# A change to a kernel

A Trainium2 kernel in Tile. Each change is traced through the code before it is run; then its result is given, and at the end why.

## The inputs

From the reference program:

~~~python
D_MODEL = 2048
BATCH = 1
SEQ = 256
DEPTH = 1
N_MIXERS = 3
N_HEADS = 16
HEAD_DIM = D_MODEL // N_HEADS
D_FF = 4 * D_MODEL
CONV_WIDTH = 31
MOBA_BLOCK = 256
MOBA_TOPK = 3
MOBA_Q_CHUNK = 16
FOX_Q_BLOCK = 128
NORM_EPS = 1e-6
NEG_INF = -1e30
LAYER_MIXERS = tuple(i % N_MIXERS for i in range(DEPTH))
N_CONV = LAYER_MIXERS.count(0)
N_MOBA = LAYER_MIXERS.count(1)
N_FOX = LAYER_MIXERS.count(2)
HEAD_DIM_2 = 128
N_HEADS_A = D_MODEL // 256
N_KV_A = max(1, N_HEADS_A // 4)
N_HEADS_B = D_MODEL // 256
GRID_W = 64
NA_ROWS = 8
NA_COLS = 16
Q_BLOCK = 128
ROPE_THETA = 10000.0
ROPE_AXIS_DIM = HEAD_DIM_2 // 2
D_FF_2 = -(-(8 * D_MODEL) // (3 * 256)) * 256
IN_SPLITS = (
    N_HEADS_A * HEAD_DIM_2,
    N_KV_A * HEAD_DIM_2,
    N_KV_A * HEAD_DIM_2,
    N_HEADS_B * HEAD_DIM_2,
    N_HEADS_B * HEAD_DIM_2,
    N_HEADS_B * HEAD_DIM_2,
    D_MODEL,
    D_MODEL,
)
D_IN = sum(IN_SPLITS)
_drawn_inputs = setup_inputs
def setup_inputs(seed=0):
    out = dict(first_inputs(seed))
    for name, value in second_inputs(seed + 1).items():
        if name != "x":
            out[name + "_2"] = value
    return out
def setup_inputs(seed=0):
    import zlib
    import numpy as np
    out = dict(_drawn_inputs(seed))
    spreads = {}
    factors = {'norm1_g': 4.596,
     'norm2_g': 3.33,
     'conv_b_in': 4.764,
     'conv_ln_g': 4.229,
     'conv_ln_b': 4.739,
     'conv_b_out': 2.927,
     'b_ada_2': 5.749,
     'norm1_w_2': 8.0,
     'q_norm_w_2': 8.0,
     'k_norm_w_2': 8.0,
     'nat_rpb_2': 51.242,
     'norm2_w_2': 6.909,
     'conv_dw_b': 3.667}
    for name, (base, spread) in spreads.items():
        noise = np.random.default_rng([zlib.crc32(name.encode()), seed]).standard_normal(out[name].shape)
        drawn = base * np.exp(spread * noise) if base else spread * noise
        out[name] = jnp.asarray(drawn.astype(out[name].dtype))
    for name, factor in factors.items():
        out[name] = (out[name] * factor).astype(out[name].dtype)
    return out
~~~

## The kernel

This version passes the check below.

~~~python
import math
from contextlib import ExitStack
import numpy as np
import concourse.bass as bass
import concourse.tile as tile
from concourse import mybir
F32 = mybir.dt.float32
F32R = mybir.dt.float32r
AF = mybir.ActivationFunctionType
ALU = mybir.AluOpType
AX = mybir.AxisListType
P = 128
D = 2048
KB = D // P
S = 256
HD = 128
GRID_W = 64
NA_ROWS = 8
NA_COLS = 16
CONV_W = 31
D_FF = 8192
D_FF2 = 5632
EPS = 1e-6
SCALE = HD ** -0.5
FF_GROUPS = (16, 14, 14)
AHEAD = 1
CONV_PACE = 1.1
QKV_ORDER = [8, 9, 10, 11, *range(8)] + [b + i for i in range(8) for b in (12, 20, 28)]
_VEC = [
    ("c", 16), ("c_2", 16), ("norm1_g", 16), ("norm2_g", 16), ("mod_b", 96),
    ("conv_b_in", 32), ("conv_dw_b", 16), ("conv_ln_g", 16), ("conv_ln_b", 16),
    ("conv_b_out", 16), ("norm1_w_2", 16), ("norm2_w_2", 16), ("b_ada_2", 96),
    ("final_w_2", 16), ("q_norm_w_2", 1), ("k_norm_w_2", 1), ("conv_dw_w", 16 * CONV_W),
]
VOFF = {}
_o = 0
for _n, _w in _VEC:
    VOFF[_n] = _o
    _o += _w
NVEC = _o
C_COS, C_SIN, C_ROT, C_FLIP, C_ID, C_MASK, NCONST = 0, 256, 512, 640, 768, 896, 960
class Builder:
    def __init__(self, ctx, tc, a):
        self.tc, self.nc, self.a = tc, tc.nc, a
        pool = lambda n, b, **k: ctx.enter_context(tc.tile_pool(name=n, bufs=b, **k))
        self.big = pool("big", 1)
        self.wp = pool("wp", 4)
        self.sp = pool("sp", 4)
        self.tp = pool("tp", 8)
        self.ps = pool("ps", 5, space=bass.MemoryType.PSUM)
        self.n = 0
        self.jobs = []
        self.rate = self.due = 0.0
        self.stages = []
        self.plan, self.ahead = self.weights(), []
    def nm(self, s):
        self.n += 1
        return f"{s}_{self.n}"
    def t1(self, w=S):
        return self.tp.tile([P, w], F32, tag="t1", name=self.nm("t1"))
    def t2(self):
        return self.tp.tile([P, 2, S], F32, tag="t2", bufs=2, name=self.nm("t2"))
    def small(self, w=16):
        return self.tp.tile([P, w], F32, tag="sm", bufs=4, name=self.nm("sm"))
    def keep(self, shape, name):
        return self.big.tile(shape, F32, tag=name, name=name)
    def mmps(self):
        return self.ps.tile([P, 2 * S], F32, tag="mm", name=self.nm("mm"))
    def aux(self):
        return self.ps.tile([P, 2 * S], F32, tag="aux", bufs=3, name=self.nm("aux"))
    def vec(self, name, i=0, n=1):
        o = VOFF[name] + i
        return self.vecs[:, o:o + n]
    def split(self, hi, lo, src):
        self.nc.scalar.copy(hi, src)
        self.nc.vector.tensor_tensor(out=lo, in0=src, in1=hi, op=ALU.subtract)
    def weights(self):
        a = self.a
        out = []
        for j in range(16):
            out += [(a["conv_in"][16 + j], 16, False), (a["conv_in"][j], 16)]
        out += [(a["conv_out"][j], 16) for j in range(16)]
        for g in range(4):
            out += [(a["w1"][g * 16 + j], 16) for j in range(16)]
            out += [(a["w2"][j][:, g * D:(g + 1) * D], 16) for j in range(16)]
        out += [(a["win"][b], 16) for b in QKV_ORDER]
        out += [(a["win"][b], 16) for b in (36, 52)]
        for j in range(16):
            if j < 15:
                out += [(a["win"][b + j + 1], 16) for b in (36, 52)]
            out.append((a["oab"][j], 16))
        out += [(a["wout"][j], 16) for j in range(16)]
        f0 = 0
        for n in FF_GROUPS:
            out += [((a["wg"] if j % 2 == 0 else a["wu"])[f0 + j // 2], 16) for j in range(2 * n)]
            out += [(a["wd"][j][:, f0 * P:(f0 + n) * P], n) for j in range(16)]
            f0 += n
        return out
    def take(self):
        while self.plan and len(self.ahead) <= AHEAD:
            self.ahead.append(self.load_w(*self.plan.pop(0)))
        return self.ahead.pop(0)
    def load_w(self, src, nk=16, parted=True):
        w = self.wp.tile([P, nk, P], F32, tag="wf", name=self.nm("wf"))
        self.nc.sync.dma_start(out=w, in_=src.rearrange("p (k c) -> p k c", c=P))
        if not parted:
            return w
        parts = []
        for k0 in range(0, nk, 8):
            n = min(8, nk - k0)
            wh = self.sp.tile([P, n, P], F32R, tag="wh", name=self.nm("wh"))
            wl = self.sp.tile([P, n, P], F32R, tag="wl", name=self.nm("wl"))
            self.split(wh, wl, w[:, k0:k0 + n, :])
            parts.append((wh, wl))
        return parts
    def mm(self, ps, w, k, x, first, last):
        wh, wl = w[k // 8]
        h, l = wh[:, k % 8, :], wl[:, k % 8, :]
        full = x.rearrange("p a t -> p (a t)")
        def main():
            self.nc.tensor.matmul(ps, lhsT=h, rhs=full, start=first, stop=last, skip_group_check=True)
        def corr():
            self.nc.tensor.matmul(ps[:, :S], lhsT=l, rhs=x[:, 0, :], start=False, stop=False, skip_group_check=True)
        if last:
            corr()
            main()
        else:
            main()
            corr()
    def mm_group(self, ws, x, ks, xs=None):
        xs = xs or ks
        pss = [self.mmps() for _ in ws]
        for i, (k, kx) in enumerate(zip(ks, xs)):
            for ps, w in zip(pss, ws):
                self.mm(ps, w, k, x[:, kx], i == 0, i == len(ks) - 1)
        return pss
    def linear(self, n, x, nk, evict, step=None, lead=3):
        j = 0
        while j < n:
            g = lead if j == 0 else 1
            g = min(g, n - j)
            ws = [self.take() for i in range(g)]
            pss = self.mm_group(ws, x, list(range(nk)))
            for i in range(g):
                evict(j + i, pss[i])
                if step:
                    step()
            j += g
    def total(self, ps, bias=None, out=None):
        nc = self.nc
        tb = self.t1()
        s = self.t1() if out is None else out
        if bias is None:
            nc.scalar.copy(tb, ps[:, S:])
        else:
            nc.scalar.activation(tb, ps[:, S:], AF.Identity, bias=bias)
        nc.vector.tensor_tensor(out=s, in0=ps[:, :S], in1=tb, op=ALU.add)
        return s
    def mod_part(self, src, part, cvec, bias, out):
        nc = self.nc
        H = D // 2
        red = self.small()
        for half in range(2):
            acc = self.wp.tile([P, H], F32, tag="acc", bufs=1, name=self.nm("acc"))
            c0 = part * D + half * H
            for k in range(0, KB, 2):
                w = self.wp.tile([P, 2, H], F32, tag="wf", name=self.nm("wm"))
                nc.sync.dma_start(out=w, in_=src[k * P:(k + 2) * P, c0:c0 + H].rearrange("(k p) c -> p k c", p=P))
                for i in range(2):
                    if k + i == 0:
                        nc.vector.tensor_scalar_mul(acc, w[:, 0], cvec[:, 0:1])
                    else:
                        nc.vector.scalar_tensor_tensor(out=acc, in0=w[:, i], scalar=cvec[:, k + i:k + i + 1], in1=acc,
                                                       op0=ALU.mult, op1=ALU.add)
                yield
            for g in range(2):
                tr = self.aux()
                for j in range(4):
                    nc.tensor.transpose(tr[:, j * P:(j + 1) * P], acc[:, (4 * g + j) * P:(4 * g + j + 1) * P],
                                        self.ident)
                nc.vector.tensor_reduce(out=red[:, 8 * half + 4 * g:8 * half + 4 * g + 4],
                                        in_=tr.rearrange("p (j k) -> p j k", k=P), op=ALU.add, axis=AX.X)
        nc.vector.tensor_add(out=out, in0=red, in1=bias)
        yield
    def mod_part_pe(self, src, part, cpad, bias, out):
        nc = self.nc
        row = self.aux()
        for k in range(KB):
            w = self.wp.tile([P, D], F32, tag="wf", name=self.nm("wm"))
            nc.sync.dma_start(out=w, in_=src[k * P:(k + 1) * P, part * D:(part + 1) * D])
            for j in range(4):
                nc.tensor.matmul(row[32 * j:32 * j + 32, :], lhsT=cpad[:, k], rhs=w[:, j * 512:(j + 1) * 512],
                                 start=(k == 0), stop=(k == KB - 1), skip_group_check=True)
            yield
        rows = self.t2().rearrange("p a t -> p (a t)")
        nc.scalar.copy(rows, row)
        tr = self.aux()
        for b in range(4):
            nc.tensor.transpose(tr[:, b * P:(b + 1) * P], rows[:, b * P:(b + 1) * P], self.ident)
        nc.vector.tensor_tensor(out=out.rearrange("p (j b) -> p j b", j=4),
                                in0=tr.rearrange("p (b j c) -> p j b c", b=4, j=4)[:, :, :, 0],
                                in1=bias.rearrange("p (j b) -> p j b", j=4), op=ALU.add)
        yield
    def run(self, gen):
        for _ in gen:
            pass
    def pace(self, rate):
        self.rate = rate
    def step(self, n=None):
        self.due += self.rate if n is None else n
        while self.due >= 1 and self.jobs:
            self.due -= 1
            while self.jobs:
                try:
                    next(self.jobs[0])
                    break
                except StopIteration:
                    self.jobs.pop(0)
        if not self.jobs:
            self.due = 0.0
    def flush(self):
        while self.jobs:
            self.step(1)
    def advance(self):
        for g in list(self.stages):
            try:
                next(g)
            except StopIteration:
                self.stages.remove(g)
    def rstd(self, ps, out=None):
        nc = self.nc
        v, y, t = self.t1(), self.t1(), self.t1()
        nc.scalar.activation(y, ps, AF.Sqrt, bias=self.eps)
        nc.vector.tensor_scalar_add(v, ps, EPS)
        nc.vector.reciprocal(y, y)
        nc.vector.tensor_tensor(out=t, in0=y, in1=y, op=ALU.mult)
        nc.vector.scalar_tensor_tensor(out=t, in0=t, scalar=-0.5, in1=v, op0=ALU.mult, op1=ALU.mult)
        r = self.t1() if out is None else out
        nc.vector.scalar_tensor_tensor(out=r, in0=t, scalar=1.5, in1=y, op0=ALU.add, op1=ALU.mult)
        return r
    def warm_sqrt(self, src):
        d = self.small(1)
        self.nc.scalar.activation(d, src, AF.Sqrt, scale=0.0, bias=self.eps)
    def sq_into(self, ps, src, first, last, ones=None):
        sq = self.t1()
        self.nc.scalar.activation(sq, src, AF.Square)
        self.nc.tensor.matmul(ps, lhsT=self.ones_d if ones is None else ones, rhs=sq, start=first, stop=last)
    def norm_to(self, dst, ps, a, b):
        nc = self.nc
        r = self.rstd(ps)
        for kb in range(KB):
            h = self.t1()
            nc.vector.tensor_tensor(out=h, in0=self.x[:, kb], in1=r, op=ALU.mult)
            h2 = self.t1()
            nc.scalar.activation(h2, h, AF.Identity, scale=a[:, kb:kb + 1], bias=b[:, kb:kb + 1])
            self.split(dst[:, kb, 0], dst[:, kb, 1], h2)
    def gain(self, name, sc, g):
        t = self.keep([P, 16], name)
        self.nc.vector.scalar_tensor_tensor(out=t, in0=sc, scalar=1.0, in1=g, op0=ALU.add, op1=ALU.mult)
        return t
    def actHL(self, tag):
        return self.big.tile([P, KB, 2, S], F32R, tag=tag, name=self.nm(tag))
    def head_norm_rope(self, q, w):
        nc = self.nc
        ps = self.aux()
        self.sq_into(ps[:, :S], q, True, True, ones=self.ones_h)
        r = self.rstd(ps[:, :S])
        nc.vector.scalar_tensor_tensor(out=q, in0=q, scalar=w, in1=r, op0=ALU.mult, op1=ALU.mult)
        yield
        yield
        rot = self.aux()
        nc.tensor.matmul(rot[:, :S], lhsT=self.rot, rhs=q, start=True, stop=True)
        ta, tb = self.t1(), self.t1()
        nc.vector.tensor_tensor(out=ta, in0=q, in1=self.cos, op=ALU.mult)
        nc.vector.tensor_tensor(out=tb, in0=rot[:, :S], in1=self.sin, op=ALU.mult)
        nc.vector.tensor_tensor(out=q, in0=ta, in1=tb, op=ALU.add)
    def tokens_first(self, v, out):
        nc = self.nc
        tr = self.aux()
        for kb in range(2):
            nc.tensor.transpose(tr[:, kb * P:(kb + 1) * P], v[:, kb * P:(kb + 1) * P], self.ident)
        nc.scalar.copy(out, tr[:, :S])
    def attend(self, q, k, v, dst, bias=None):
        nc = self.nc
        sc = self.aux()
        for b in range(2):
            nc.tensor.matmul(sc[:, b * S:(b + 1) * S], lhsT=q[:, b * P:(b + 1) * P], rhs=k,
                             start=(b == 0), stop=(b == 1), skip_group_check=True)
        p = self.t2()
        m, l = self.small(2), self.small(2)
        if bias is None:
            src = sc.rearrange("p (b k) -> p b k", b=2)
            scale = SCALE
        else:
            src = p
            scale = 1.0
            for b in range(2):
                nc.vector.scalar_tensor_tensor(out=p[:, b], in0=sc[:, b * S:(b + 1) * S], scalar=SCALE, in1=bias[b],
                                               op0=ALU.mult, op1=ALU.add)
        nc.vector.tensor_reduce(out=m, in_=src, op=ALU.max, axis=AX.X)
        nc.vector.tensor_scalar_mul(m, m, -scale)
        for b in range(2):
            nc.scalar.activation(p[:, b], src[:, b], AF.Exp, scale=scale, bias=m[:, b:b + 1],
                                 accum_out=l[:, b:b + 1])
        nc.vector.reciprocal(l, l)
        for b in range(2):
            nc.vector.tensor_scalar_mul(p[:, b], p[:, b], l[:, b:b + 1])
        yield
        yield
        tr = self.aux()
        for kb in range(2):
            for b in range(2):
                nc.tensor.transpose(tr[:, kb * S + b * P:kb * S + (b + 1) * P], p[:, b, kb * P:(kb + 1) * P], self.ident)
        pt = self.t2()
        nc.scalar.copy(pt.rearrange("p a t -> p (a t)"), tr)
        yield
        o = self.aux()
        for kb in range(2):
            nc.tensor.matmul(o[:, :S], lhsT=v[:, kb * P:(kb + 1) * P], rhs=pt[:, kb], start=(kb == 0), stop=(kb == 1))
        self.split(dst[:, 0], dst[:, 1], o[:, :S])
    def build(self):
        nc, a = self.nc, self.a
        vecs = self.vecs = self.keep([P, NVEC], "vecs")
        nc.sync.dma_start(out=vecs, in_=a["vecs"])
        const = self.keep([P, NCONST], "const")
        nc.sync.dma_start(out=const, in_=a["const"])
        self.cos, self.sin = const[:, C_COS:C_COS + S], const[:, C_SIN:C_SIN + S]
        self.rot, self.flip = const[:, C_ROT:C_ROT + P], const[:, C_FLIP:C_FLIP + P]
        self.ident = const[:, C_ID:C_ID + P]
        mask = const[:, C_MASK:C_MASK + GRID_W]
        self.ones_d = self.keep([P, P], "ones_d")
        nc.vector.memset(self.ones_d, 1.0 / D)
        self.eps = self.keep([P, 1], "eps")
        nc.vector.memset(self.eps, EPS)
        self.ones_h = self.keep([P, P], "ones_h")
        nc.vector.memset(self.ones_h, 1.0 / HD)
        x = self.x = self.keep([P, KB, S], "x")
        nc.sync.dma_start(out=x, in_=a["xT"].rearrange("p (k t) -> p k t", t=S))
        sc = self.keep([P, 32], "silu_c")
        nc.scalar.activation(sc, vecs[:, 0:32], AF.Silu)
        mods = self.keep([P, 192], "mods")
        mod = lambda b, i: mods[:, b * 96 + i * 16:b * 96 + (i + 1) * 16]
        co = self.big.tile([P, KB * S + KB * 32], F32, tag="m", name="co")
        cpad = co[:, KB * S:].rearrange("p (k c) -> p k c", c=32)
        co = co[:, :KB * S].rearrange("p (k t) -> p k t", t=S)
        nc.vector.memset(cpad, 0.0)
        nc.vector.tensor_copy(cpad[:, :, 0:1], sc[:, 0:16].unsqueeze(2))
        def mod_job_pe(i):
            return self.mod_part_pe(a["mod_w"], i, cpad, self.vec("mod_b", i * 16, 16), mod(0, i))
        def mod_job(b, i):
            return self.mod_part(a["mod_w"] if b == 0 else a["w_ada"], i, sc[:, b * 16:(b + 1) * 16],
                                 self.vec("mod_b" if b == 0 else "b_ada_2", i * 16, 16), mod(b, i))
        SH1, SC1, G1, SH2, SC2, G2 = range(6)
        st = self.aux()
        for kb in range(KB):
            self.sq_into(st[:, :S], x[:, kb], kb == 0, kb == KB - 1)
        xn = self.big.tile([P, KB, S], F32, tag="uHL", name="xn")
        r = self.rstd(st[:, :S])
        for kb in range(KB):
            nc.vector.tensor_tensor(out=xn[:, kb], in0=x[:, kb], in1=r, op=ALU.mult)
        self.run(mod_job_pe(SC1))
        self.run(mod_job_pe(SH1))
        a1 = self.gain("a1", mod(0, SC1), self.vec("norm1_g", 0, 16))
        h = self.actHL("hHL")
        for kb in range(KB):
            nc.scalar.activation(xn[:, kb], xn[:, kb], AF.Identity, scale=a1[:, kb:kb + 1],
                                 bias=mod(0, SH1)[:, kb:kb + 1])
            self.split(h[:, kb, 0], h[:, kb, 1], xn[:, kb])
        self.jobs = [mod_job_pe(G1), mod_job_pe(SC2), mod_job_pe(SH2)]
        self.pace(CONV_PACE)
        mean = self.aux()
        def conv_block(i, u):
            dst = co[:, i]
            w = lambda j: self.vec("conv_dw_w", i * CONV_W + j)
            nc.vector.tensor_scalar(out=dst, in0=u, scalar1=w(CONV_W - 1), scalar2=self.vec("conv_dw_b", i),
                                    op0=ALU.mult, op1=ALU.add)
            for j in range(CONV_W - 2, -1, -1):
                s = CONV_W - 1 - j
                nc.vector.scalar_tensor_tensor(out=dst[:, s:], in0=u[:, :S - s], scalar=w(j), in1=dst[:, s:],
                                               op0=ALU.mult, op1=ALU.add)
            nc.tensor.matmul(mean[:, :S], lhsT=self.ones_d, rhs=dst, start=(i == 0), stop=(i == KB - 1))
        for i in range(KB):
            w = self.take()
            ps = self.mmps()
            for k in range(KB):
                nc.tensor.matmul(ps[:, :S], lhsT=w[:, k], rhs=xn[:, k], start=(k == 0), stop=(k == KB - 1))
            sg = self.t1()
            nc.scalar.activation(sg, ps[:, :S], AF.Sigmoid, bias=self.vec("conv_b_in", i + 16))
            self.step()
            ps = self.mm_group([self.take()], h, list(range(KB)))[0]
            s = self.total(ps, bias=self.vec("conv_b_in", i))
            u = self.tp.tile([P, S], F32, tag="u", bufs=2, name=self.nm("u"))
            nc.vector.tensor_tensor(out=u, in0=s, in1=sg, op=ALU.mult)
            self.step()
            conv_block(i, u)
        self.warm_sqrt(sg[:, 0:1])
        mu = self.t1()
        nc.scalar.copy(mu, mean[:, :S])
        var = self.aux()
        for kb in range(KB):
            nc.vector.tensor_tensor(out=co[:, kb], in0=co[:, kb], in1=mu, op=ALU.subtract)
            self.sq_into(var[:, :S], co[:, kb], kb == 0, kb == KB - 1)
        r = self.rstd(var[:, :S])
        self.flush()
        s = self.actHL("uHL")
        for kb in range(KB):
            nc.vector.tensor_tensor(out=co[:, kb], in0=co[:, kb], in1=r, op=ALU.mult)
            t = self.t1()
            nc.scalar.activation(t, co[:, kb], AF.Silu, scale=self.vec("conv_ln_g", kb),
                                 bias=self.vec("conv_ln_b", kb))
            self.split(s[:, kb, 0], s[:, kb, 1], t)
        def residual(j, ps, g, bias=None, stat=None):
            t = self.total(ps, bias)
            nc.vector.scalar_tensor_tensor(out=x[:, j], in0=t, scalar=g[:, j:j + 1], in1=x[:, j],
                                           op0=ALU.mult, op1=ALU.add)
            if stat is not None:
                self.sq_into(stat, x[:, j], j == 0, j == KB - 1)
        g1 = self.keep([P, 16], "g1")
        nc.vector.tensor_scalar_add(g1, mod(0, G1), 1.0)
        st = self.aux()
        self.linear(16, s, KB,
                    lambda j, ps: residual(j, ps, g1, self.vec("conv_b_out", j), st[:, :S]))
        a2 = self.gain("a2", mod(0, SC2), self.vec("norm2_g", 0, 16))
        h = self.actHL("hHL")
        self.norm_to(h, st[:, :S], a2, mod(0, SH2))
        self.jobs = [mod_job(0, G2)] + [mod_job(1, i) for i in (SC1, SH1, G1)]
        self.pace(17 / 16)
        g2 = self.keep([P, 16], "g2")
        st = self.aux()
        for g in range(4):
            u = self.actHL("uHL")
            def ev_up(j, ps, u=u):
                t, r, v = self.total(ps), self.t1(), self.t1()
                nc.scalar.activation(r, t, AF.Relu)
                nc.scalar.activation(v, r, AF.Square)
                self.split(u[:, j, 0], u[:, j, 1], v)
            self.linear(16, h, KB, ev_up, step=self.step,
                        lead=3 if g == 0 else 1)
            if g == 0:
                self.pace(0.47)
                nc.vector.tensor_scalar_add(g2, mod(0, G2), 1.0)
            last = g == 3
            self.linear(16, u, KB,
                        lambda j, ps, last=last: residual(j, ps, g2, None, st[:, :S] if last else None),
                        step=self.step, lead=1)
        self.flush()
        a3 = self.gain("a3", mod(1, SC1), self.vec("norm1_w_2", 0, 16))
        h = self.actHL("hHL")
        self.norm_to(h, st[:, :S], a3, mod(1, SH1))
        NB = 8 * 6 * GRID_W
        att = self.big.tile([P, NB + 19 * S], F32, tag="m", name="att")
        bias = att[:, :NB].rearrange("p (h i c) -> p h i c", h=8, i=6)
        rows = att[:, NB:].rearrange("p (n t) -> p n t", t=S)
        kv, qg, vr = rows[:, 0:4], rows[:, 4:12], rows[:, 16:19]
        qk = rows[:, 12:16].rearrange("p (i n) t -> p i n t", n=2)
        rpb = a["rpb"]
        def build_bias():
            for hh in range(8):
                raw = self.t2().rearrange("p a t -> p (a t)")[:, :6 * GRID_W]
                for rl in range(2):
                    src = bass.AP(tensor=rpb.tensor, offset=(hh * 15 + 5 - rl) * 127, ap=[[1, 64], [127, 6], [1, 64]])
                    nc.sync.dma_start(out=raw[rl * 64:(rl + 1) * 64].rearrange("p (i c) -> p i c", i=6), in_=src)
                yield
                ps = self.aux()
                nc.tensor.matmul(ps[:, :6 * GRID_W], lhsT=self.flip, rhs=raw, start=True, stop=True)
                nc.vector.tensor_tensor(out=bias[:, hh], in0=ps[:, :6 * GRID_W].rearrange("p (i c) -> p i c", i=6),
                                        in1=mask.unsqueeze(1).to_broadcast([P, 6, GRID_W]), op=ALU.add)
        y = self.actHL("uHL")
        self.stages = [build_bias()]
        def value(t, out):
            self.tokens_first(t, out)
            yield
        def gqa(i):
            yield from self.attend(qg[:, i], kv[:, i // 4], kv[:, 2 + i // 4], y[:, i])
        def nat(t, i):
            v = vr[:, i % 3]
            self.tokens_first(t, v)
            bb = bias[:, i].rearrange("p i c -> p (i c)")
            yield from self.attend(qk[:, i % 2, 0], qk[:, i % 2, 1], v, y[:, 8 + i],
                                   bias=(bb[:, 2 * GRID_W:6 * GRID_W], bb[:, :4 * GRID_W]))
        def ev_qkv(j, ps):
            blk = QKV_ORDER[j]
            new = None
            if blk < 10:
                t = qg[:, blk] if blk < 8 else kv[:, blk - 8]
                self.total(ps, out=t)
                new = self.head_norm_rope(t, self.vec("q_norm_w_2" if blk < 8 else "k_norm_w_2"))
            elif blk < 12:
                new = value(self.total(ps), kv[:, blk - 8])
            elif blk < 28:
                n, i = (blk - 12) // 8, (blk - 12) % 8
                self.total(ps, out=qk[:, i % 2, n])
                if n:
                    new = gqa(i)
            else:
                new = nat(self.total(ps), blk - 28)
            self.advance()
            if new is not None:
                self.stages.append(new)
        self.jobs = [mod_job(1, SC2), mod_job(1, SH2)]
        self.pace(0.4)
        self.linear(len(QKV_ORDER), h, KB, ev_qkv, step=self.step)
        m = self.actHL("m")
        def gates(j):
            out = []
            for b in (36 + j, 52 + j):
                g = self.t1()
                nc.scalar.activation(g, self.total(self.mm_group([self.take()], h, list(range(16)))[0]),
                                     AF.Tanh, scale=0.5)
                out.append(g)
                self.advance()
            return out
        nxt = gates(0)
        for j in range(16):
            sa, sb = nxt
            if j < 15:
                nxt = gates(j + 1)
            while self.stages:
                self.advance()
            w = self.take()
            oa = self.total(self.mm_group([w], y, list(range(8)))[0])
            nc.vector.scalar_tensor_tensor(out=sa, in0=sa, scalar=1.0, in1=oa, op0=ALU.add, op1=ALU.mult)
            ob = self.total(self.mm_group([w], y, list(range(8, 16)))[0])
            nc.vector.scalar_tensor_tensor(out=sb, in0=sb, scalar=1.0, in1=ob, op0=ALU.add, op1=ALU.mult)
            nc.vector.tensor_tensor(out=sa, in0=sa, in1=sb, op=ALU.add)
            nc.scalar.mul(m[:, j, 0], sa, 0.5)
            nc.vector.scalar_tensor_tensor(out=m[:, j, 1], in0=sa, scalar=0.5, in1=m[:, j, 0],
                                           op0=ALU.mult, op1=ALU.subtract)
            self.step(1.2)
        self.flush()
        self.warm_sqrt(sb[:, 0:1])
        st = self.aux()
        self.linear(16, m, KB,
                    lambda j, ps: residual(j, ps, mod(1, G1), None, st[:, :S]), lead=1)
        a4 = self.gain("a4", mod(1, SC2), self.vec("norm2_w_2", 0, 16))
        h = self.actHL("hHL")
        self.norm_to(h, st[:, :S], a4, mod(1, SH2))
        self.jobs = [mod_job(1, G2)]
        self.pace(0.6)
        st = self.aux()
        f0 = 0
        for gi, n in enumerate(FF_GROUPS):
            u = self.actHL("uHL")
            tmp = {}
            def ev_ff(j, ps, u=u, tmp=tmp):
                t = self.total(ps)
                if j % 2 == 0:
                    g = self.t1()
                    nc.scalar.activation(g, t, AF.Silu)
                    tmp[j] = g
                else:
                    g = tmp.pop(j - 1)
                    v = self.t1()
                    nc.vector.tensor_tensor(out=v, in0=t, in1=g, op=ALU.mult)
                    self.split(u[:, j // 2, 0], u[:, j // 2, 1], v)
            self.linear(2 * n, h, KB, ev_ff,
                        step=self.step, lead=3 if gi == 0 else 1)
            last = gi == 2
            if last:
                self.warm_sqrt(u[:, n - 1, 0, 0:1])
            self.linear(16, u, n,
                        lambda j, ps, last=last: residual(j, ps, mod(1, G2), None, st[:, :S] if last else None),
                        lead=1)
            f0 += n
        r = self.rstd(st[:, :S])
        out = a["out"].rearrange("p (k t) -> p k t", t=S)
        for kb in range(KB):
            nc.vector.scalar_tensor_tensor(out=x[:, kb], in0=x[:, kb], scalar=self.vec("final_w_2", kb), in1=r,
                                           op0=ALU.mult, op1=ALU.mult)
            if kb % 4 == 3:
                nc.sync.dma_start(out=out[:, kb - 3:kb + 1], in_=x[:, kb - 3:kb + 1])
def _constants():
    f = np.float32
    t = np.arange(S)
    inv = (f(10000.0) ** (-np.arange(0, 64, 2, dtype=f) / f(64))).astype(f)
    ang = np.concatenate([(t // GRID_W).astype(f)[:, None] * inv, (t % GRID_W).astype(f)[:, None] * inv], axis=1)
    c = np.zeros((P, NCONST), f)
    c[:, C_COS:C_COS + S] = np.repeat(np.cos(ang).T, 2, axis=0)
    c[:, C_SIN:C_SIN + S] = np.repeat(np.sin(ang).T, 2, axis=0)
    for i in range(HD // 2):
        c[2 * i + 1, C_ROT + 2 * i] = -1.0
        c[2 * i, C_ROT + 2 * i + 1] = 1.0
    for r in range(2):
        for i in range(GRID_W):
            c[r * GRID_W + GRID_W - 1 - i, C_FLIP + r * GRID_W + i] = 1.0
    c[:, C_ID:C_ID + P] = np.eye(P, dtype=f)
    col = np.arange(P) % GRID_W
    cs = np.clip(col - NA_COLS // 2, 0, GRID_W - NA_COLS)[:, None]
    kc = np.arange(GRID_W)[None]
    c[:, C_MASK:C_MASK + GRID_W] = np.where((kc >= cs) & (kc < cs + NA_COLS), 0.0, -1e30)
    return c
def _blocks(w):
    k, n = w.shape
    return np.ascontiguousarray(w.reshape(k // P, P, n // P, P).transpose(2, 1, 0, 3)).reshape(n // P, P, k)
def _layout(i):
    i = {k: np.asarray(v) for k, v in i.items()}
    cols = []
    for name, w in _VEC:
        v = i[name]
        if name == "conv_dw_w":
            v = v[0].reshape(CONV_W, KB, P).transpose(2, 1, 0).reshape(P, -1)
        else:
            v = v.reshape(w, P).T
        cols.append(v)
    return {
        "vecs": np.ascontiguousarray(np.concatenate(cols, axis=1)),
        "const": _constants(),
        "xT": np.ascontiguousarray(i["x"][0].reshape(S, KB, P).transpose(2, 1, 0)).reshape(P, KB * S),
        "rpb": np.pad(i["nat_rpb_2"][0], ((0, 0), (0, 0), (48, 48))),
        "mod_w": np.ascontiguousarray(i["mod_w"][0]),
        "w_ada": np.ascontiguousarray(i["w_ada_2"][0]),
        "conv_in": _blocks(i["conv_w_in"][0]),
        "conv_out": _blocks(i["conv_w_out"][0]),
        "w1": _blocks(i["mlp_w1"][0]),
        "w2": _blocks(i["mlp_w2"][0]),
        "win": _blocks(i["w_in_2"][0]),
        "oab": np.concatenate([_blocks(i["w_oa_2"][0]), _blocks(i["w_ob_2"][0])], axis=2),
        "wout": _blocks(i["w_out_2"][0]),
        "wg": _blocks(i["w_ffn_gate_2"][0]),
        "wu": _blocks(i["w_ffn_up_2"][0]),
        "wd": _blocks(i["w_ffn_down_2"][0]),
    }
def kernel(**inputs):
    import concourse.bacc as bacc
    from concourse.bass_utils import run_bass_kernel_spmd
    arrays = _layout(inputs)
    nc = bacc.Bacc("TRN2", target_bir_lowering=False, num_devices=1)
    a = {}
    for name, arr in arrays.items():
        a[name] = nc.dram_tensor(f"in_{name}_dram", arr.shape, mybir.dt.from_np(arr.dtype), kind="ExternalInput").ap()
    a["out"] = nc.dram_tensor("out_0_dram", (P, KB * S), F32, kind="ExternalOutput").ap()
    with tile.TileContext(nc) as tc, ExitStack() as ctx:
        Builder(ctx, tc, a).build()
    r = run_bass_kernel_spmd(nc, [{f"in_{n}_dram": v for n, v in arrays.items()}], core_ids=[0])
    o = np.asarray(r.results[0]["out_0_dram"])
    return np.ascontiguousarray(o.reshape(P, KB, S).transpose(2, 1, 0)).reshape(1, S, D)
~~~

## The check

Each version is built for the chip and then run in the instruction-level simulator with its race detector on. The run must end, and the outputs must be finite and agree with the reference within bounds. A version can fail by a data race, a semaphore race, a deadlock, NaN or inf, wrong values, a read of memory that it has not written, or a refusal by the build. The simulator fills memory that was never written with NaN and refuses most reads of bytes that still belong to an earlier tile. Tile gives a tile its slot at its first write; tiles of one tag take their slots in the order in which the code first writes them, while other ready work may be reordered; a deadlock over slots is found when the kernel is built.

## Change 1, to the kernel above

~~~diff
--- before.py
+++ after.py
@@ -25,6 +25,9 @@
 FF_GROUPS = (16, 14, 14)
 AHEAD = 1
 CONV_PACE = 1.1
+NATIVE = tuple(range(16))
+PE_CONV = (14, 15)
+NDIAG = 28
 QKV_ORDER = [8, 9, 10, 11, *range(8)] + [b + i for i in range(8) for b in (12, 20, 28)]
 _VEC = [
     ("c", 16), ("c_2", 16), ("norm1_g", 16), ("norm2_g", 16), ("mod_b", 96),
@@ -52,6 +55,7 @@
         self.jobs = []
         self.rate = self.due = 0.0
         self.stages = []
+        self.ndiag = 0
         self.plan, self.ahead = self.weights(), []
     def nm(self, s):
         self.n += 1
@@ -78,7 +82,7 @@
         a = self.a
         out = []
         for j in range(16):
-            out += [(a["conv_in"][16 + j], 16, False), (a["conv_in"][j], 16)]
+            out += [(a["conv_in"][16 + j], 16, j not in NATIVE), (a["conv_in"][j], 16)]
         out += [(a["conv_out"][j], 16) for j in range(16)]
         for g in range(4):
             out += [(a["w1"][g * 16 + j], 16) for j in range(16)]
@@ -204,8 +208,8 @@
     def run(self, gen):
         for _ in gen:
             pass
-    def pace(self, rate):
-        self.rate = rate
+    def pace(self, rate, wait=0):
+        self.rate, self.due = rate, -wait * rate
     def step(self, n=None):
         self.due += self.rate if n is None else n
         while self.due >= 1 and self.jobs:
@@ -230,17 +234,30 @@
     def rstd(self, ps, out=None):
         nc = self.nc
         v, y, t = self.t1(), self.t1(), self.t1()
-        nc.scalar.activation(y, ps, AF.Sqrt, bias=self.eps)
+        nc.scalar.activation(y, ps, AF.Abs_reciprocal_sqrt, bias=self.eps)
         nc.vector.tensor_scalar_add(v, ps, EPS)
-        nc.vector.reciprocal(y, y)
         nc.vector.tensor_tensor(out=t, in0=y, in1=y, op=ALU.mult)
         nc.vector.scalar_tensor_tensor(out=t, in0=t, scalar=-0.5, in1=v, op0=ALU.mult, op1=ALU.mult)
         r = self.t1() if out is None else out
         nc.vector.scalar_tensor_tensor(out=r, in0=t, scalar=1.5, in1=y, op0=ALU.add, op1=ALU.mult)
         return r
-    def warm_sqrt(self, src):
+    def warm_rsqrt(self, src):
         d = self.small(1)
-        self.nc.scalar.activation(d, src, AF.Sqrt, scale=0.0, bias=self.eps)
+        self.nc.scalar.activation(d, src, AF.Abs_reciprocal_sqrt, scale=0.0, bias=self.eps)
+    def square_sum(self, ps, src, j):
+        nc = self.nc
+        if j == 0:
+            self.sqs = self.tp.tile([P, S], F32, tag="sqs", bufs=1, name=self.nm("sqs"))
+            nc.scalar.activation(self.sqs, src, AF.Square)
+            return
+        sq = self.t1()
+        nc.scalar.activation(sq, src, AF.Square)
+        if j < KB - 1:
+            nc.vector.tensor_tensor(out=self.sqs, in0=self.sqs, in1=sq, op=ALU.add)
+        if j == KB - 2:
+            nc.tensor.matmul(ps, lhsT=self.ones_d, rhs=self.sqs, start=True, stop=False)
+        if j == KB - 1:
+            nc.tensor.matmul(ps, lhsT=self.ones_d, rhs=sq, start=False, stop=True)
     def sq_into(self, ps, src, first, last, ones=None):
         sq = self.t1()
         self.nc.scalar.activation(sq, src, AF.Square)
@@ -250,10 +267,11 @@
         r = self.rstd(ps)
         for kb in range(KB):
             h = self.t1()
-            nc.vector.tensor_tensor(out=h, in0=self.x[:, kb], in1=r, op=ALU.mult)
-            h2 = self.t1()
-            nc.scalar.activation(h2, h, AF.Identity, scale=a[:, kb:kb + 1], bias=b[:, kb:kb + 1])
-            self.split(dst[:, kb, 0], dst[:, kb, 1], h2)
+            nc.vector.scalar_tensor_tensor(out=h, in0=self.x[:, kb], scalar=a[:, kb:kb + 1], in1=r,
+                                           op0=ALU.mult, op1=ALU.mult)
+            nc.scalar.activation(dst[:, kb, 0], h, AF.Identity, bias=b[:, kb:kb + 1])
+            nc.vector.scalar_tensor_tensor(out=dst[:, kb, 1], in0=h, scalar=b[:, kb:kb + 1], in1=dst[:, kb, 0],
+                                           op0=ALU.add, op1=ALU.subtract)
     def gain(self, name, sc, g):
         t = self.keep([P, 16], name)
         self.nc.vector.scalar_tensor_tensor(out=t, in0=sc, scalar=1.0, in1=g, op0=ALU.add, op1=ALU.mult)
@@ -340,8 +358,9 @@
         nc.scalar.activation(sc, vecs[:, 0:32], AF.Silu)
         mods = self.keep([P, 192], "mods")
         mod = lambda b, i: mods[:, b * 96 + i * 16:b * 96 + (i + 1) * 16]
-        co = self.big.tile([P, KB * S + KB * 32], F32, tag="m", name="co")
-        cpad = co[:, KB * S:].rearrange("p (k c) -> p k c", c=32)
+        co = self.big.tile([P, KB * S + KB * 32 + NDIAG * P], F32, tag="m", name="co")
+        diag = co[:, KB * S + KB * 32:].rearrange("p (n c) -> p n c", c=P)
+        cpad = co[:, KB * S:KB * S + KB * 32].rearrange("p (k c) -> p k c", c=32)
         co = co[:, :KB * S].rearrange("p (k t) -> p k t", t=S)
         nc.vector.memset(cpad, 0.0)
         nc.vector.tensor_copy(cpad[:, :, 0:1], sc[:, 0:16].unsqueeze(2))
@@ -353,7 +372,7 @@
         SH1, SC1, G1, SH2, SC2, G2 = range(6)
         st = self.aux()
         for kb in range(KB):
-            self.sq_into(st[:, :S], x[:, kb], kb == 0, kb == KB - 1)
+            self.square_sum(st[:, :S], x[:, kb], kb)
         xn = self.big.tile([P, KB, S], F32, tag="uHL", name="xn")
         r = self.rstd(st[:, :S])
         for kb in range(KB):
@@ -372,6 +391,18 @@
         def conv_block(i, u):
             dst = co[:, i]
             w = lambda j: self.vec("conv_dw_w", i * CONV_W + j)
+            if i in PE_CONV:
+                acc = self.mmps()
+                for j in range(CONV_W - 1, -1, -1):
+                    s = CONV_W - 1 - j
+                    d = diag[:, self.ndiag % NDIAG]
+                    self.ndiag += 1
+                    nc.scalar.activation(d, self.ident, AF.Identity, scale=w(j))
+                    nc.tensor.matmul(acc[:, s:S], lhsT=d, rhs=u[:, :S - s], start=(s == 0), stop=(j == 0),
+                                     skip_group_check=True)
+                nc.scalar.activation(dst, acc[:, :S], AF.Identity, bias=self.vec("conv_dw_b", i))
+                nc.tensor.matmul(mean[:, :S], lhsT=self.ones_d, rhs=dst, start=(i == 0), stop=(i == KB - 1))
+                return
             nc.vector.tensor_scalar(out=dst, in0=u, scalar1=w(CONV_W - 1), scalar2=self.vec("conv_dw_b", i),
                                     op0=ALU.mult, op1=ALU.add)
             for j in range(CONV_W - 2, -1, -1):
@@ -380,12 +411,16 @@
                                                op0=ALU.mult, op1=ALU.add)
             nc.tensor.matmul(mean[:, :S], lhsT=self.ones_d, rhs=dst, start=(i == 0), stop=(i == KB - 1))
         for i in range(KB):
-            w = self.take()
-            ps = self.mmps()
-            for k in range(KB):
-                nc.tensor.matmul(ps[:, :S], lhsT=w[:, k], rhs=xn[:, k], start=(k == 0), stop=(k == KB - 1))
             sg = self.t1()
-            nc.scalar.activation(sg, ps[:, :S], AF.Sigmoid, bias=self.vec("conv_b_in", i + 16))
+            if i in NATIVE:
+                w = self.take()
+                ps = self.mmps()
+                for k in range(KB):
+                    nc.tensor.matmul(ps[:, :S], lhsT=w[:, k], rhs=xn[:, k], start=(k == 0), stop=(k == KB - 1))
+                nc.scalar.activation(sg, ps[:, :S], AF.Sigmoid, bias=self.vec("conv_b_in", i + 16))
+            else:
+                s = self.total(self.mm_group([self.take()], h, list(range(KB)))[0])
+                nc.scalar.activation(sg, s, AF.Sigmoid, bias=self.vec("conv_b_in", i + 16))
             self.step()
             ps = self.mm_group([self.take()], h, list(range(KB)))[0]
             s = self.total(ps, bias=self.vec("conv_b_in", i))
@@ -393,13 +428,13 @@
             nc.vector.tensor_tensor(out=u, in0=s, in1=sg, op=ALU.mult)
             self.step()
             conv_block(i, u)
-        self.warm_sqrt(sg[:, 0:1])
+        self.warm_rsqrt(sg[:, 0:1])
         mu = self.t1()
         nc.scalar.copy(mu, mean[:, :S])
         var = self.aux()
         for kb in range(KB):
             nc.vector.tensor_tensor(out=co[:, kb], in0=co[:, kb], in1=mu, op=ALU.subtract)
-            self.sq_into(var[:, :S], co[:, kb], kb == 0, kb == KB - 1)
+            self.square_sum(var[:, :S], co[:, kb], kb)
         r = self.rstd(var[:, :S])
         self.flush()
         s = self.actHL("uHL")
@@ -410,11 +445,19 @@
                                  bias=self.vec("conv_ln_b", kb))
             self.split(s[:, kb, 0], s[:, kb, 1], t)
         def residual(j, ps, g, bias=None, stat=None):
+            if stat is not None and j == KB - 1 and bias is None:
+                t = self.t1()
+                nc.vector.scalar_tensor_tensor(out=t, in0=ps[:, S:], scalar=g[:, j:j + 1], in1=x[:, j],
+                                               op0=ALU.mult, op1=ALU.add)
+                nc.vector.scalar_tensor_tensor(out=x[:, j], in0=ps[:, :S], scalar=g[:, j:j + 1], in1=t,
+                                               op0=ALU.mult, op1=ALU.add)
+                self.square_sum(stat, x[:, j], j)
+                return
             t = self.total(ps, bias)
             nc.vector.scalar_tensor_tensor(out=x[:, j], in0=t, scalar=g[:, j:j + 1], in1=x[:, j],
                                            op0=ALU.mult, op1=ALU.add)
             if stat is not None:
-                self.sq_into(stat, x[:, j], j == 0, j == KB - 1)
+                self.square_sum(stat, x[:, j], j)
         g1 = self.keep([P, 16], "g1")
         nc.vector.tensor_scalar_add(g1, mod(0, G1), 1.0)
         st = self.aux()
@@ -424,7 +467,7 @@
         h = self.actHL("hHL")
         self.norm_to(h, st[:, :S], a2, mod(0, SH2))
         self.jobs = [mod_job(0, G2)] + [mod_job(1, i) for i in (SC1, SH1, G1)]
-        self.pace(17 / 16)
+        self.pace(17 / 11, 4)
         g2 = self.keep([P, 16], "g2")
         st = self.aux()
         for g in range(4):
@@ -498,7 +541,7 @@
             if new is not None:
                 self.stages.append(new)
         self.jobs = [mod_job(1, SC2), mod_job(1, SH2)]
-        self.pace(0.4)
+        self.pace(0.1)
         self.linear(len(QKV_ORDER), h, KB, ev_qkv, step=self.step)
         m = self.actHL("m")
         def gates(j):
@@ -526,9 +569,9 @@
             nc.scalar.mul(m[:, j, 0], sa, 0.5)
             nc.vector.scalar_tensor_tensor(out=m[:, j, 1], in0=sa, scalar=0.5, in1=m[:, j, 0],
                                            op0=ALU.mult, op1=ALU.subtract)
-            self.step(1.2)
+            self.step(1.9)
         self.flush()
-        self.warm_sqrt(sb[:, 0:1])
+        self.warm_rsqrt(sb[:, 0:1])
         st = self.aux()
         self.linear(16, m, KB,
                     lambda j, ps: residual(j, ps, mod(1, G1), None, st[:, :S]), lead=1)
@@ -536,7 +579,7 @@
         h = self.actHL("hHL")
         self.norm_to(h, st[:, :S], a4, mod(1, SH2))
         self.jobs = [mod_job(1, G2)]
-        self.pace(0.6)
+        self.pace(0.6, 4)
         st = self.aux()
         f0 = 0
         for gi, n in enumerate(FF_GROUPS):
@@ -557,7 +600,7 @@
                         step=self.step, lead=3 if gi == 0 else 1)
             last = gi == 2
             if last:
-                self.warm_sqrt(u[:, n - 1, 0, 0:1])
+                self.warm_rsqrt(u[:, n - 1, 0, 0:1])
             self.linear(16, u, n,
                         lambda j, ps, last=last: residual(j, ps, mod(1, G2), None, st[:, :S] if last else None),
                         lead=1)
~~~

### Trace

1. Hunks in diff order.
   - Constants `NATIVE`, `PE_CONV`, `NDIAG` and the counter `self.ndiag`.
   - `weights()`: the third tuple member becomes `j not in NATIVE`.
   - `pace(rate, wait=0)`: now also sets `self.due = -wait * rate`.
   - `rstd` and `warm_rsqrt`: `Abs_reciprocal_sqrt` on ScalarE, and the reciprocal is dropped.
   - `square_sum`: new tag `sqs` with bufs=1, [P,256] F32, and two matmuls into the statistic bank.
   - `norm_to`: two fused DVE ops and one ACT op per block.
   - `co` grows by 28*128 floats, named `diag`, inside tag `m`.
   - `conv_block`: blocks 14 and 15 use a PE path with an `mm` bank.
   - The conv loop gains a branch on `NATIVE`.
   - `residual`: a special form for j=15 without bias.
   - Pacing: `17/11, 4`; `0.1`; `step(1.9)`; `0.6, 4`.

2. Is there room? Tag `m` previously had a maximum of 16*2*256*4 = 32768 B from `actHL("m")`. The new `co` is 4096+512+3584 = 8192 floats, also 32768 B, so the tag does not grow. The only growth is `sqs`, 1024 B.
   - big: vecs 898*4 = 3592, const 3840, ones 1024, eps 4, x 16384, silu_c 128, mods 768, three 32768 tags = 98304, six gains 384. Total 124428.
   - wp: 4*8192+4096 = 36864. sp: 8*4096 = 32768.
   - tp: 8192+4096+256+2048+1024 = 15616.
   - The sum is 209676 B, against about 208 KiB. Rounding the small tiles up to 128 B adds under 1 KiB, so it fits.

3. Does `j not in NATIVE` alter a weight? `NATIVE` covers 0..15, so the value is False for every j, as before. The native branch then indexes `w[:, k]` on an unparted tile, which matches. The else branch never runs.

4. Does the PE conv sum the right taps? For j=30, s=0: `acc[:, 0:256]`, start=True, writes all columns. For j=15, s=15: `acc[:, 15:256]` takes `u[:, :241]`. For j=0, s=30: 226 columns, stop=True. Every later matmul lands on columns whose bits the first one set, so it adds. Each stationary operand is `ident` scaled per partition, which is diagonal, hence its own transpose. The bias comes once, in the evacuation.
   The diag slots: the 29th activation reuses slot 0 and waits for the first matmul, which reads only slot 0 and `u`. There is no cycle. `diag` is written before each read.

5. Is `square_sum` complete? j=0 writes `sqs`; j=1..14 add; j=14 then issues `start=True, stop=False`; j=15 adds its own square with `start=False, stop=True`. All sixteen enter. The one-slot tag sees uses that follow each other (input norm, variance, conv_out, last MLP group, wout, last FF group), and each ends before the next j=0.
   The statistic's bank is now first written at j=14, later than before, which shortens its hold on an `aux` slot.

6. Are the arithmetic rewrites right? In `rstd`, y approximates 1/sqrt(v), and `(-0.5*y*y*v + 1.5)*y` is the Newton step. The Trainium skill's ScalarE page warns of accuracy for `Rsqrt` and `Reciprocal`; it does not say so of this function, and the step corrects a small error anyway.
   `norm_to`: high part `h+b` rounded to F32R, low part `(h+b)-hi`, with h = x*a*r. This equals the old split.
   `residual` for j=15: each DVE op has one PSUM tensor input, within the PSUM page's limit of one. The result is g*(upper+lower)+x.

7. Does the first new pacing still produce `mod(0, G2)` before `g2` reads it? `mod_part` yields 8 times per half, 16 before the closing `tensor_add`. The closing `nc.vector.tensor_add(out=out, in0=red, in1=bias)` runs during the 17th `next`. The start is due = -4*17/11 = -6.18. The 16 steps of the first up-linear add 24.73, leaving 18.54, so 18 nexts. The 17th is included, and `g2` reads written bytes. The remaining jobs meet `self.flush()` before `a3`.

8. Attention: 36 steps of 0.1 and 16 of 1.9 advance SC2 and SH2. `self.flush()` stands before `a4` and `norm_to`, so any shortfall is made up there.

9. Does `self.pace(0.6, 4)` produce `mod(1, G2)` in time? `self.jobs = [mod_job(1, G2)]` again needs 17 nexts. The due starts at -2.4. Group 0 has n=16, so its first linear makes 2*16 = 32 step calls, the three-wide lead included.
   - Trip 1: due -1.8, no next.
   - Trip 6: due 1.2, first next, 0.2 left.
   - After trip 32: total -2.4 + 32*0.6 = 16.8, so 16 nexts, with 0.8 left.

   The 16th next loads k=14 of half 1 and stops at its yield. The last transposes and the `tensor_add` into `mods[:, 176:192]` have not been emitted.

10. Is there a flush or step before the reader? After the gate/up linear come `last = gi == 2`, the skipped warm call, and `self.linear(16, u, n, ... residual(j, ps, mod(1, G2), ...), lead=1)` without `step`. There is no flush. At j=0, `scalar_tensor_tensor(... scalar=g[:, j:j + 1], in1=x[:, j] ...)` reads `mods` column 176.
    Does any earlier write cover it? `mods` has its own tag, and its writers are the mod jobs alone, each on its own 16 columns. No memset covers it. The write comes only in group 1, when `step` resumes: due 0.8+0.6 reaches 1 on its first trip. Tile orders that write behind the recorded reads; it cannot move it ahead of them. The old pace gave 32*0.6 = 19.2, hence at least 17 nexts, so the wait of 4 creates the fault.

11. Weighing: conv on PE, squared sums, space and the other paces close. Step 9 is a fixed count, the same on every schedule. All sixteen residuals of FF group 0 use a gate that has never been written, and the simulator's fill there is NaN. The first event is the read itself, so the forecast is a read of unwritten memory.

Verdict before the run: it reads memory that it has not written, or goes out of bounds (chance of passing: 3 in 100).

### Result

The version read memory that it had not written, or went out of bounds.

~~~text
RuntimeError: Attempt to read data for sbuf tensor mods_84 (id: 13) accessed memory that's uninitialized
~~~

## Trying a fix

Steps 9 and 10 found this fault: `mods_84` is the `mods` tile, and its unwritten bytes are the `mod(1, G2)` gate. A repair needs a seventeenth `next` within 32 trips. Raising the rate keeps the new wait of 4. The other paces meet their count or a flush.

~~~diff
--- before.py
+++ after.py
@@ -580,5 +580,5 @@
         self.norm_to(h, st[:, :S], a4, mod(1, SH2))
         self.jobs = [mod_job(1, G2)]
-        self.pace(0.6, 4)
+        self.pace(0.65, 4)
         st = self.aux()
         f0 = 0
~~~

The due starts at -2.6 and 32 trips add 20.8, leaving 18.2, so the seventeenth `next` falls on trip 31 and the gate is written before the first residual of group 0. No tile is added; only the places of the job's loads and transposes shift. The remaining risk is a fault that the read hid, such as the accuracy of `Abs_reciprocal_sqrt` or an ordering fault in the last FF group. It weighs little. Chance of passing: 92 in 100.

The patched version passed the check.

The run confirms that the seventeenth `next` now comes before the gate's first reader, with the wait of 4 kept; the patched version was not run on a chip. The patch cures the fault and gives up only the pace of 0.6. "A repair needs a seventeenth `next` within 32 trips" is too narrow: a `self.flush()` between the gate/up `linear` and the down `linear` would also supply it, without changing the rate.

## Why change 1 failed

The rule is that Tile orders a read only behind writes that precede it in program order; the message shows a read with none before it. Before the change, the preceding flush left `due` at 0 and the old `pace` kept it there, which left room for the job's final write. A chip would be harmed too: the code would use leftover SBUF bytes as the gate in all sixteen residuals of group 0 (not run).

The trace in hindsight. The forecast was right, and for the real cause. Steps 9 and 10 decided it and hold: the count of nexts falls one short, and neither flush nor step stands before the reader. Step 7's count also holds, so the first `G2` was complete. The space total of 209676 B recounts correctly. The patched version's pass settles, for the simulator, the open doubts on the PE convolution, `square_sum` and `Abs_reciprocal_sqrt`, whose lines it leaves unchanged. Step 6 left the accuracy of that function on a chip unsettled, and it remains so.

To carry over. When a change delays or slows a paced generator job, count the `next` calls it receives before the first reader of its output, against the call that performs its final write, and look for a flush between them.
